# A change to a kernel

A Trainium2 kernel in Tile. Each change is traced through the code before it is run; then its result is given, and at the end why.

## The inputs

From the reference program:

~~~python
D_MODEL = 1024
BATCH = 1
SEQ = 512
DEPTH = 1
NSA_HEADS = 8
NSA_KV_GROUPS = 2
NSA_HEAD_DIM = 64
NSA_WIDTH = NSA_HEADS * NSA_HEAD_DIM
NSA_KV_WIDTH = NSA_KV_GROUPS * NSA_HEAD_DIM
CMP_LEN = 32
CMP_STRIDE = 16
CMP_HIDDEN = 256
SEL_BLOCK = 64
SEL_TOPN = 16
WINDOW = 512
Q_BLOCK = 128
ROPE_THETA = 500000.0
ROPE_DIM = NSA_HEAD_DIM // 4
RET_HEADS = 4
RET_QK_DIM = 128
RET_V_DIM = 256
RET_QK_WIDTH = RET_HEADS * RET_QK_DIM
RET_V_WIDTH = RET_HEADS * RET_V_DIM
RET_CHUNK = 128
RET_ROPE_BASE = 10000.0
RMS_EPS = 1e-6
GN_EPS = 1e-6
PROJ_SIZES = (
    NSA_WIDTH,
    NSA_KV_WIDTH,
    NSA_KV_WIDTH,
    NSA_KV_WIDTH,
    NSA_KV_WIDTH,
    NSA_KV_WIDTH,
    NSA_KV_WIDTH,
    NSA_HEADS * 3,
    NSA_WIDTH,
    RET_QK_WIDTH,
    RET_QK_WIDTH,
    RET_V_WIDTH,
    RET_V_WIDTH,
    D_MODEL,
    D_MODEL,
)
PROJ_TOTAL = sum(PROJ_SIZES)
D_MIX = 2 * D_MODEL
ATTN_WIDTH = D_MIX // 2
SB_HEAD_DIM = 64
SB_HEADS = ATTN_WIDTH // SB_HEAD_DIM
SB_BLOCK = 128
def setup_inputs(seed=0):
    out = dict(first_inputs(seed))
    for name, value in second_inputs(seed + 1).items():
        if name != "x":
            out[name + "_2"] = value
    return out
def setup_inputs(seed=0):
    import zlib
    import numpy as np
    out = dict(_drawn_inputs(seed))
    spreads = {}
    factors = {'b_nsa_gate': 7.661,
     'cmp_pe_k': 8.0,
     'cmp_pe_v': 8.0,
     'ffn1_pre_g_2': 5.284,
     'ffn1_post_g_2': 7.416,
     'mix_pre_g_2': 3.578,
     'conv_b_2': 4.508,
     'd_skip_2': 24.848,
     'ssd_norm_g_2': 6.818,
     'attn_norm_g_2': 7.096,
     'mix_post_g_2': 4.838,
     'xa_pre_g_2': 5.901,
     'mem_g_2': 3.881,
     'xa_post_g_2': 23.727,
     'ffn2_pre_g_2': 105.152,
     'ffn2_post_g_2': 198.532}
    for name, (base, spread) in spreads.items():
        noise = np.random.default_rng([zlib.crc32(name.encode()), seed]).standard_normal(out[name].shape)
        drawn = base * np.exp(spread * noise) if base else spread * noise
        out[name] = __import__('jax').numpy.asarray(drawn.astype(out[name].dtype))
    for name, factor in factors.items():
        out[name] = (out[name] * factor).astype(out[name].dtype)
    return out
~~~

## The kernel

This version passes the check below. Parts that the changes do not touch are left out, as marked.

~~~python
from contextlib import ExitStack
import concourse.bass as bass
import concourse.tile as tile
from concourse import mybir
from concourse._compat import with_exitstack
F32 = mybir.dt.float32
F32R = mybir.dt.float32r
AF = mybir.ActivationFunctionType
ALU = mybir.AluOpType
AX = mybir.AxisListType
PSUM = bass.MemoryType.PSUM
EPS = 1e-6
DELAY = 6500.0
TINY = 1.1754943508222875e-38
S = 512
NT = 4
D = 1024
DFF = 2816
C_ID, C_TRI, C_ALL = 0, 128, 256
B_NCOS, B_NSIN, B_RCOS, B_RSIN, B_DEC = 0, 64, 128, 640, 1152
B_CAUS = 1152 + 4 * 512
B_CMP, B_VALID, B_ALL = B_CAUS + 512, B_CAUS + 640, B_CAUS + 644
C_S = 16 + 4 * 128
@with_exitstack
def block_kernel(ctx, tc, A, out, upto=99):
    nc = tc.nc
    V, ACT, PE, POOL = nc.vector, nc.scalar, nc.tensor, nc.gpsimd
    def pool(name, bufs, space=None, stack=ctx):
        kw = {"space": space} if space is not None else {}
        return stack.enter_context(tc.tile_pool(name=name, bufs=bufs, reuse_waits="tile", **kw))
    constp = pool("const", 1)
    xp = pool("xp", 1)
    wp = pool("wp", 2)
    gp = pool("gp", 2)
    ap_ = pool("act", 1)
    sm = pool("sm", 6)
    hp = pool("hp", 2)
# ... lines 38 to 41 left out
    cst = constp.tile([128, C_ALL], F32, name="cst")
# ... lines 43 to 46 left out
    half = constp.tile([128, 16], F32, name="half")
    V.memset(half, -0.5)
    def bcast(src, n, tile_):
        nc.sync.dma_start(tile_, bass.AP(tensor=src.tensor, offset=src.offset, ap=[[0, 128], [1, n]]))
        return tile_
    def gain(name):
        g = gp.tile([128, D], F32, name="gain")
        src = A[name]
        return bcast(src if len(src.shape) == 1 else src[0], D, g)
    def rpow(v, mul, eps, n=1):
        a = sm.tile([128, 16], F32, name="rp_a", bufs=4)
        V.tensor_scalar(a[:, :n], v, mul, eps, op0=ALU.mult, op1=ALU.add)
        r = sm.tile([128, 16], F32, name="rp_r", bufs=4)
        POOL.tensor_tensor(r[:, :n], a[:, :n], half[:, :n], op=ALU.pow)
        return r[:, :n]
    def split(hi, lo, src, scale=None):
        if scale is None:
            ACT.activation(hi, src, AF.Copy)
            V.tensor_tensor(lo, src, hi.bitcast(F32), op=ALU.subtract)
        else:
            ACT.activation(hi, src, AF.Copy, scale=scale)
            V.scalar_tensor_tensor(lo, src, scale, hi.bitcast(F32), op0=ALU.mult, op1=ALU.subtract)
    def after(ins, *others):
        for o in others:
            tc.add_manual_dep(ins.ins, o.ins.name, mybir.DependencyInfo(mybir.DependencyClass.Sync, mybir.DependencyReason.DATA),
                              reason="one run of float32 products")
    def wraw(src, k0, nk, c0, w, raw=None):
        if raw is None:
            raw = wp.tile([128, 1024], F32, name="raw", bufs=3)
        rv = raw[:, :nk * w].rearrange("p (k c) -> p k c", k=nk)
        nc.sync.dma_start(rv, src[k0 * 128:(k0 + nk) * 128, c0:c0 + w].rearrange("(k p) c -> p k c", p=128))
        return raw, rv
    def wload(src, k0, nk, c0, w, slot=None):
        raw, _ = wraw(src, k0, nk, c0, w)
        n = nk * w
        hi, lo = slot() if slot else (wp.tile([128, 1024], F32R, name="whi"), wp.tile([128, 1024], F32R, name="wlo"))
        split(hi[:, :n], lo[:, :n], raw[:, :n])
        return (hi[:, :n].rearrange("p (k c) -> p k c", k=nk), lo[:, :n].rearrange("p (k c) -> p k c", k=nk))
    clock, pend = [0.0], []
    def tick(n):
        clock[0] += max(107.0, n * 0.42)
        while pend and pend[0][0] <= clock[0]:
            pend.pop(0)[1]()
    def later(delay, f):
        pend.append((clock[0] + delay, f))
    def flush():
        while pend:
            pend.pop(0)[1]()
    turn = {}
    def bank(of=(0, 1, 2, 3)):
        n = turn[of] = turn.get(of, -1) + 1
        return mmp.tile([128, 512], F32, name="mm", tag=f"mm{of[n % len(of)]}")
    def new_act():
        return (ap_.tile([128, NT, 8, 128], F32R, name="a_hi"), ap_.tile([128, NT, 8, 128], F32R, name="a_lo"))
    def act_get(pair, k0=0):
        hi, lo = pair
        def get(k, t0, t1):
            return hi[:, t0:t1, k - k0, :], lo[:, t0:t1, k - k0, :]
        return get
    def proj_T(src, c0, ncols, get, consume, K=8, nt=NT, splits=None, of=(0, 1, 2, 3)):
        first = True
        for cc in range(0, ncols, 256):
# ... lines 109 to 114 left out
            for kc in range(0, K, ks):
                nk = min(ks, K - kc)
                hi, lo = wload(src, kc, nk, c0 + cc, w)
                for si, (t0, t1) in enumerate(spl):
                    for j in range(nj):
                        wj = min(128, w - j * 128)
                        o = banks[j][:wj, t0 * 128:t1 * 128]
                        for k in range(nk):
                            xh, xl = get(kc + k, t0, t1)
                            wh, wl = hi[:, k, j * 128:j * 128 + wj], lo[:, k, j * 128:j * 128 + wj]
                            for n, (a, b) in enumerate(((wh, xh), (wh, xl), (wl, xh))):
                                PE.matmul(o, a, b, start=(kc + k == 0 and n == 0 and si == 0),
                                          stop=(kc + k == K - 1 and n == 2), skip_group_check=True)
                                tick((t1 - t0) * 128)
            for j in range(nj):
                consume(cc // 128 + j, banks[j][:min(128, w - j * 128), :nt * 128])
    def lead_T(groups, get, slots, splits=((0, 2), (2, 4))):
        hls = []
        for src, c0, _ in groups:
            hls.append([wload(src, kc, 4, c0, 256, slots.pop(0)) for kc in (0, 4)])
        banks = [[bank() for _ in range(2)] for _ in groups]
        for si, (t0, t1) in enumerate(splits):
            if si:
                flush()
            for g, (_, _, consume) in enumerate(groups):
                for kc in range(2):
                    hi, lo = hls[g][kc]
                    for j in range(2):
                        for k in range(4):
                            xh, xl = get(kc * 4 + k, t0, t1)
                            wh, wl = hi[:, k, j * 128:j * 128 + 128], lo[:, k, j * 128:j * 128 + 128]
                            for n, (a, b) in enumerate(((wh, xh), (wh, xl), (wl, xh))):
                                PE.matmul(banks[g][j][:, t0 * 128:t1 * 128], a, b, start=(kc + k + n + si == 0),
                                          stop=(kc == 1 and k == 3 and n == 2), skip_group_check=True)
                                tick((t1 - t0) * 128)
                if t1 == NT:
                    for j in range(2):
                        consume(j, banks[g][j])
    def proj_X(src, c0, w, get, consume, K=8, nt=NT, tail=1, kp=2, korder=None, between=None, slots=(), ready=None):
        banks = [bank() for _ in range(nt)]
        nch = (K + kp - 1) // kp
        ko = korder or list(range(K))
        def mms(t, ch, hl):
            for k in range(kp):
                kk = ch * kp + k
                if kk >= K:
                    continue
                xh, xl = get(ko[kk], t, t + 1)
                xh, xl = xh[:, 0, :], xl[:, 0, :]
                wh, wl = hl[0][:, k, :], hl[1][:, k, :]
                for n, (a, b) in enumerate(((xh, wh), (xl, wh), (xh, wl))):
                    PE.matmul(banks[t][:, :w], a, b, start=(kk == 0 and n == 0), stop=(kk == K - 1 and n == 2))
                    tick(w)
        for ch in range(nch - tail):
            hl = wload(src, ko[ch * kp], min(kp, K - ch * kp), c0, w)
            for t in range(nt):
                mms(t, ch, hl)
            if between:
                between(ch)
        slots = (None,) * (tail - len(slots)) + tuple(slots)
        last = ready or [(ch, wload(src, ko[ch * kp], min(kp, K - ch * kp), c0, w, slots[ch - nch])) for ch in range(nch - tail, nch)]
        for t in range(nt):
            for ch, hl in last:
                mms(t, ch, hl)
            consume(t, banks[t][:, :w])
        if between:
            between(nch - 1)
    def transpose_split(src, n, dst_pair, t, scale=None, k0=0, of=None):
        for q in range(0, n, 4):
            m = min(4, n - q)
            if of:
                tp = bank(of).rearrange("p (j q) -> p j q", j=4)
            else:
                tp = tpp.tile([128, 4, 128], F32, name="tp") if q else sp.tile([128, 4, 128], F32, name="s")
            for j in range(m):
                PE.transpose(tp[:, j], src[:, (q + j) // 4, (q + j) % 4 * 128:][:, :128], ident)
            split(dst_pair[0][:, t, k0 + q:k0 + q + m], dst_pair[1][:, t, k0 + q:k0 + q + m], tp[:, :m], scale)
    def halved(v):
        return v.rearrange("p (a b) -> p a b", b=512)
    def prenorm_tile(src, g, pair, t, h=None, delay=None):
        while len(pend) > 1:
            pend.pop(0)[1]()
        if h is None:
            h = halved(hp.tile([128, D], F32, name="h"))
        src, g = halved(src), halved(g)
        ss = sm.tile([128, 1], F32, name="ss")
        ACT.activation(h, src, AF.Square, accum_out=ss)
        r = rpow(ss, 1.0 / D, EPS)
        V.scalar_tensor_tensor(h, src, r, g, op0=ALU.mult, op1=ALU.mult)
        if delay is None:
            transpose_split(h, 8, pair, t)
        else:
            later(delay, lambda: transpose_split(h, 8, pair, t))
    def post_pre(src, K, get, g_post, half_scale, g_pre, fg, last=False, dst=None, korder=None, slots=(), tail=1, delay=DELAY):
        gpost = gain(g_post)
        gpre = None if last else gain(g_pre)
        x_sb = xb["x"]
        sss = [None] * NT
        pair = None if last else (dst() if dst else new_act())
        mul, eps = (4.0 / D, 4.0 * EPS) if half_scale else (1.0 / D, EPS)
        def evac(hf):
            def f(t, bank):
                fgt = fg[:, t if hf == 0 else NT + t % 2]
                ss = sm.tile([128, 2], F32, name=f"pss{t}", bufs=1) if hf == 0 else sss[t]
                sss[t] = ss
                ACT.activation(fgt, bank, AF.Square, accum_out=ss[:, hf:hf + 1])
                V.tensor_tensor(fgt, bank, gpost[:, hf * 512:(hf + 1) * 512], op=ALU.mult)
                if hf == 1:
                    s2 = sm.tile([128, 1], F32, name="s2")
                    V.tensor_tensor(s2, ss[:, 0:1], ss[:, 1:2], op=ALU.add)
                    r = rpow(s2, mul, eps)
                    for q in range(2):
                        xs = x_sb[:, t, q * 512:(q + 1) * 512]
                        V.scalar_tensor_tensor(xs, fg[:, t if q == 0 else NT + t % 2], r, xs, op0=ALU.mult, op1=ALU.add)
                        if last:
                            nc.sync.dma_start(out[0].rearrange("(t p) d -> p t d", p=128)[:, t, q * 512:(q + 1) * 512], xs)
                    if not last:
                        prenorm_tile(x_sb[:, t], gpre, pair, t, None, delay)
            return f
        for hf in range(2):
            proj_X(src, hf * 512, 512, get, evac(hf), K=K, korder=korder, tail=max(tail, len(slots)) if hf else 1, slots=slots if hf else ())
        if delay is None:
            flush()
        return pair
    def store_x():
        x_sb = xb["x"]
        for t in range(NT):
            nc.sync.dma_start(out[0].rearrange("(t p) d -> p t d", p=128)[:, t], x_sb[:, t])
    PAIRS = ((0, 0), (0, 1), (1, 0))
    def first_block():
        st = ExitStack()
        cb = pool("cb", 1, stack=st)
        l1 = pool("l1", 1, stack=st)
# ... lines 248 to 250 left out
        x0 = xp.tile([128, NT, D], F32, name="x_in", tag="x")
        w_in = A["w_in"]
        pair = new_act()
        hs = l1.tile([128, NT, D], F32, name="hs", tag="s3")
        spare = l1.tile([128, 4, 1024], F32R, name="wsl", tag="s1")
        kv_w = []
        for t, slot in enumerate((None, None, lambda: (spare[:, 0], spare[:, 1]), lambda: (spare[:, 2], spare[:, 3]))):
            nc.sync.dma_start(x0[:, t], x2d[:, t])
            if t == 0:
                g0 = gain("norm_pre")
                nc.sync.dma_start(cst, A["c_a"])
            prenorm_tile(x0[:, t], g0, pair, t, halved(hs[:, t]))
            kv_w.append((t, wload(w_in, 2 * t, 2, 512, 512, slot)))
        get = act_get(pair)
        cb_t = cb.tile([128, B_ALL], F32, name="cb_t")
        nc.sync.dma_start(cb_t[:, :B_RCOS], A["c_b"][:, :B_RCOS])
        ncos = cb_t[:, B_NCOS:B_NCOS + 64].rearrange("p (t d) -> p t d", t=4)
        nsin = cb_t[:, B_NSIN:B_NSIN + 64].rearrange("p (t d) -> p t d", t=4)
# ... lines 269 to 273 left out
        bg = cb.tile([128, 24], F32, name="bg")
        bcast(A["b_nsa_gate"], 24, bg)
        qS = l1.tile([128, 8, 512], F32R, name="qS", tag="s1")
        kAB = l1.tile([128, 2, 2, 2, 512], F32R, name="kAB", tag="s2")
        kA, kB = kAB[:, 0], kAB[:, 1]
        vv = n1.tile([128, NT, 2, 128], F32, name="vv")
        kvT = n1.tile([128, 4, 256], F32, name="kvT")
        gate = n1.tile([128, NT, 24], F32, name="gate")
        zn = n1.tile([128, 4, 512], F32, name="zn")
        def rope(xv, nh, t):
            c = ncos[:, t:t + 1, :].to_broadcast([128, nh, 16])
            a = l2.tile([128, 8, 16], F32, name="rp1", bufs=1)
            b = l2.tile([128, 8, 16], F32, name="rp2", bufs=1)
            V.tensor_tensor(a[:, :nh], xv[:, :, 0:16], c, op=ALU.mult)
            V.tensor_tensor(b[:, :nh, 0:8], xv[:, :, 8:16], nsin[:, t:t + 1, 0:8].to_broadcast([128, nh, 8]), op=ALU.mult)
            V.tensor_tensor(b[:, :nh, 8:16], xv[:, :, 0:8], nsin[:, t:t + 1, 8:16].to_broadcast([128, nh, 8]), op=ALU.mult)
            V.tensor_tensor(xv[:, :, 0:16], a[:, :nh], b[:, :nh], op=ALU.add)
        def doubled(xv, nh):
            d = l2.tile([128, 8, 2, 64], F32, name="dbl", tag="p")
            V.tensor_copy(d[:, :nh], xv[:, :, None, :].to_broadcast([128, nh, 2, 64]))
            for q in range(0, nh, 4):
                m = min(4, nh - q)
                tp = tpp.tile([128, 4, 128], F32, name="tp")
                for j in range(m):
                    PE.transpose(tp[:, j], d[:, q + j].rearrange("p a b -> p (a b)"), ident)
                yield q, m, tp
        def kpair(br, g, t, src):
            hi, lo = kA[:, br, g, t * 128:(t + 1) * 128], kB[:, br, g, t * 128:(t + 1) * 128]
            split(hi, lo, src)
        def ev_kv(t, bank):
            kv = l2.tile([128, 8, 64], F32, name="kvt", tag="ta")
# ... lines 305 to 316 left out
        def ev_kw(t, bank):
            kv = l2.tile([128, 8, 64], F32, name="kvt", tag="ta")
            ACT.activation(kv[:, 0:2].rearrange("p a b -> p (a b)"), bank[:, 0:128], AF.Copy)
            ACT.activation(vv[:, t, 1], bank[:, 128:256], AF.Copy)
            V.tensor_tensor(gate[:, t], bank[:, 256:280], bg, op=ALU.add)
            rope(kv[:, 0:2], 2, t)
            for q, m, tp in doubled(kv[:, 0:2], 2):
                for g in range(2):
                    kpair(1, g, t, tp[:, g])
        def ev_q(t, bank):
            qt = l2.tile([128, 8, 64], F32, name="qt", tag="ta")
            ACT.activation(qt.rearrange("p a b -> p (a b)"), bank, AF.Copy, scale=-0.125)
            rope(qt, 8, t)
            for q, m, tp in doubled(qt, 8):
                dst = qS[:, q:q + 4, t * 128:(t + 1) * 128]
                ACT.activation(dst, tp, AF.Copy)
                V.tensor_tensor(dst[64:128], tp[64:128], dst[64:128].bitcast(F32), op=ALU.subtract)
        proj_X(w_in, 512, 512, get, ev_kv, tail=4, ready=kv_w)
# ... lines 335 to 341 left out
        kcA = n1.tile([128, 2, 32], F32R, name="kcA")
        kcB = n1.tile([128, 2, 32], F32R, name="kcB")
        vcD = n1.tile([128, 2, 4, 64], F32, name="vcD")
        Rs, w2 = [], []
        for which in range(2):
            nm = "kv"[which]
            pe16 = n1.tile([16, 128], F32, name="pe16")
            nc.sync.dma_start(pe16, A[f"cmp_pe_{nm}"].rearrange("(j p) d -> j (p d)", p=2))
            w2d = n1.tile([128, 2, 2, 64], F32, name=f"w2{nm}")
# ... lines 351 to 353 left out
            tp = tpp.tile([128, 4, 128], F32, name="tp")
            PE.transpose(tp[:, 0, 0:16], pe16, ident[0:16, 0:16])
            pe2 = n1.tile([128, 16], F32, name=f"pe2{nm}")
            V.tensor_copy(pe2, tp[:, 0, 0:16])
            R = l2.tile([128, 16, 2, 32], F32, name=f"R{nm}", tag="pT")
# ... lines 359 to 364 left out
        hid = op_.tile([128, 512], F32, name="ob")[:, 0:256]
        w1t = l1.tile([128, 2, 2, 1024], F32, name="w1t", tag="s3")
        def hidden(ch):
            kc = ch * 4
            w1 = [wraw(A[f"cmp_w1_{nm}"], kc, 4, 0, 256, w1t[:, ch % 2, e])[1] for e, nm in enumerate("kv")]
            for k in range(4):
                for e in range(2):
                    PE.matmul(hid[64 * e:64 * e + 64], Rs[e][:, kc + k], w1[e][:, k], start=(kc + k == 0), stop=(kc + k == 15),
                              skip_group_check=True)
        proj_X(w_in, 0, 512, get, ev_q, between=hidden)
        h0 = l2.tile([128, 256], F32, name="h0", tag="ta")
        h1 = l2.tile([128, 256], F32, name="h1", tag="ta")
# ... lines 377 to 383 left out
        tp = tpp.tile([128, 4, 128], F32, name="tp")
        for k in range(2):
            PE.transpose(tp[:, k], h0[:, k * 128:(k + 1) * 128], ident)
        hT = n1.tile([128, 2, 64], F32, name="hT")
        V.tensor_copy(hT, tp[:, 0:2, 0:64])
        hr = n1.tile([128, 2, 2, 4, 32], F32, name="hr")
        for k in range(2):
            V.tensor_copy(hr[:, k], tp[:, k, 64:128].rearrange("p (a b) -> p a b", a=2)[:, :, None, :].to_broadcast([128, 2, 4, 32]))
        po = op_.tile([128, 512], F32, name="ob")
# ... lines 393 to 402 left out
        ns, held = [0], []
        def sbank():
            ns[0] += 1
            return bank((3,)) if ns[0] % 3 == 0 else sp.tile([128, 512], F32, name="s")
        def attention(qi):
# ... lines 408 to 414 left out
            pc = l2.tile([128, 8, 32], F32, name="pc", bufs=1)
            V.tensor_tensor(pc, s3, cmpm[:, qi:qi + 1].to_broadcast([128, 8, 32]), op=ALU.add)
            mn = l2.tile([128, 8], F32, name="mn")
# ... lines 418 to 420 left out
            c8 = l2.tile([128, 8], F32, name="c8")
# ... lines 422 to 426 left out
            tp = tpp.tile([128, 4, 128], F32, name="tp")
            for g in range(2):
                PE.transpose(tp[:, g], pc[:, g * 4:(g + 1) * 4].rearrange("p a b -> p (a b)"), ident)
            pTc = l2.tile([128, 2, 128], F32, name="pTc", bufs=1)
# ... lines 431 to 433 left out
            ob = op_.tile([128, 512], F32, name="ob").rearrange("p (a q) -> p a q", a=4)
            def compressed(*others):
                for a in range(4):
                    for e in range(2):
                        h = 2 * a + e
                        m = PE.matmul(ob[64 * e:64 * e + 64, a], vcD[:, h // 4, h % 4], pTc[:, h // 4], start=(a == 0), stop=False,
                                      skip_group_check=True)
                        if h == 0:
                            after(m, *others)
            held.append(compressed)
            nk = qi + 1
            W = nk * 128
            def values(br, a, pT):
                def f(*others):
                    g = a // 2
                    for j in range(nk):
                        for e in range(2):
                            m = PE.matmul(ob[64 * e:64 * e + 64, a], vv[:, j, br, g * 64:(g + 1) * 64], pT[:, e, j], start=False,
                                          stop=(br == 1 and j == nk - 1), skip_group_check=True)
                            if j + e == 0:
                                after(m, *others)
                    if br == 1 and a == 3:
                        zq = zn[:, :, qi * 128:(qi + 1) * 128]
                        V.tensor_tensor(zq, zq, ob, op=ALU.mult)
                return f
            for br in range(2):
                for a in range(4):
                    g = a // 2
                    p = l2.tile([128, 2, 512], F32, name="p")
                    pT = l2.tile([128, 2, 4, 128], F32, name="pT")
                    mn = sm.tile([128, 2], F32, name="mn2")
                    c2 = sm.tile([128, 2], F32, name="c2")
# ... lines 466 to 485 left out
                    for e in range(2):
                        if e == 0 or nk > 2:
                            tp = tpp.tile([128, 4, 128], F32, name="tp") if (e if nk > 2 else a % 2) else bank((2,)).rearrange("p (j q) -> p j q", j=4)
# ... lines 489 to 500 left out
        def ev_zn(j, bank):
            ACT.activation(zn[:, j], bank, AF.Tanh, scale=0.5)
            V.scalar_tensor_tensor(zn[:, j], zn[:, j], 1.0, bank, op0=ALU.add, op1=ALU.mult)
        attention(0)
        proj_T(w_in, 1304, 512, get, ev_zn, of=(0, 1))
# ... lines 506 to 508 left out
        qkr = l1.tile([128, 2, 4, 512], F32, name="qkr", tag="s3")
        qrT, krT = qkr[:, 0], qkr[:, 1]
        def ev_rot(dst):
            def f(j, bank):
                sw = l2.tile([128, 512], F32, name="ra", tag="ta")
                ACT.copy(sw[0:64], bank[64:128])
                ACT.copy(sw[64:128], bank[0:64])
                V.tensor_tensor(sw, sw, rsin, op=ALU.mult)
                V.tensor_tensor(dst[:, j], bank, rcos, op=ALU.mult)
                V.tensor_tensor(dst[:, j], dst[:, j], sw, op=ALU.add)
            return f
        proj_T(w_in, 1816, 512, get, ev_rot(qrT), of=(0, 1))
        proj_T(w_in, 2328, 512, get, ev_rot(krT), of=(0, 1))
        oaP = l1.tile([128, 2, NT, 4, 128], F32R, name="oaP", tag="s2")
# ... lines 523 to 528 left out
        zr = l1.tile([128, NT, 1024], F32, name="zr", tag="s1")
        def ev_zr(c):
            def f(t, bank):
                th = l2.tile([128, 512], F32, name="th")
                ACT.activation(th, bank, AF.Tanh, scale=0.5)
                V.scalar_tensor_tensor(zr[:, t, c * 512:(c + 1) * 512], th, 1.0, bank, op0=ALU.add, op1=ALU.mult)
            return f
        for c in range(2):
            proj_X(w_in, 3864 + c * 512, 512, get, ev_zr(c))
        vr = (xp.tile([128, NT, D], F32R, name="vr_hi", tag="x"), n2.tile([128, NT, D], F32R, name="vr_lo", tag="mb"))
        def ev_vr(c):
            def f(t, bank):
                split(*(v[:, t, c * 512:(c + 1) * 512] for v in vr), bank)
            return f
        for c in range(2):
            proj_X(w_in, 2840 + c * 512, 512, get, ev_vr(c))
        AO = [0, 512, 896, 1152]
        def retention(hp2):
            atts = []
            atl = n2.tile([128, 2, 1280], F32R, name="atl", tag="s4")
            for h in (2 * hp2, 2 * hp2 + 1):
                at = (n2.tile([128, 1280], F32R, name=f"att{h % 2}"), atl[:, h % 2])
                for j in range(NT):
                    W = 512 - 128 * j
                    sb = sp.tile([128, 512], F32, name="s")
                    PE.matmul(sb[:, :W], krT[:, h, j * 128:(j + 1) * 128], qrT[:, h, j * 128:], start=True, stop=True)
                    a = l2.tile([128, 512], F32, name="th")
# ... lines 556 to 558 left out
            for i in range(NT):
                ob = op_.tile([128, 512], F32, name="ob") if i % 2 else tpp.tile([128, 4, 128], F32, name="tp").rearrange("p a b -> p (a b)")
# ... lines 561 to 567 left out
                stt = l2.tile([128, 2, 6], F32, name="bst")
                mv = l2.tile([128, 2, 2], F32, name="bmv")
# ... lines 570 to 573 left out
                on = l2.tile([128, 2, 256], F32, name="on", tag="th")
# ... lines 575 to 580 left out
        ma = n2.tile([128, 8, 512], F32, name="ma", tag="s4")
        def ev_tanh(dst):
            def f(j, bank):
                ACT.activation(dst[:, j], bank, AF.Tanh, scale=0.5)
            return f
        mb = n2.tile([128, 8, 512], F32, name="mb")
        proj_T(w_in, 4888, 1024, get, ev_tanh(ma))
        proj_T(w_in, 5912, 1024, get, ev_tanh(mb))
        def ev_a(j, bank):
            V.scalar_tensor_tensor(ma[:, j], ma[:, j], 1.0, bank, op0=ALU.add, op1=ALU.mult)
# ... lines 591 to 594 left out
        mg = (l1.tile([128, NT, 8, 128], F32R, name="mg_hi", tag="s1"), l1.tile([128, NT, 8, 128], F32R, name="mg_lo", tag="s3"))
        def ev_b(j, bank):
            V.scalar_tensor_tensor(mb[:, j], mb[:, j], 1.0, bank, op0=ALU.add, op1=ALU.mult)
            V.tensor_tensor(mb[:, j], mb[:, j], ma[:, j], op=ALU.add)
            v = mb[:, j].rearrange("p (t q) -> p t q", t=NT)
            split(mg[0][:, :, j, :], mg[1][:, :, j, :], v, scale=0.5)
        proj_T(A["w_ret_o"], 0, 1024, act_get(obT), ev_b)
        xb["x"] = xp.tile([128, NT, D], F32, name="x_sb", tag="x")
        nc.sync.dma_start(xb["x"], x2d)
        fg = n2.tile([128, 6, 512], F32, name="fg", tag="s4")
        two = lambda a, b: lambda: (n2.tile([128, 1024], F32R, name="wsl", tag=a), n2.tile([128, 1024], F32R, name="wsl", tag=b))
        wmb = {}
        def of_mb(i):
            def f():
                if not wmb:
                    wmb[0] = n2.tile([128, 4, 1024], F32R, name="wmb", tag="mb")
                return wmb[0][:, 2 * i], wmb[0][:, 2 * i + 1]
            return f
# ... lines 613 to 615 left out
    def ffn(pair, n, nxt, last=False):
        st = ExitStack()
        l1 = pool(f"f{n}a", 1, stack=st)
        l2 = pool(f"f{n}b", 2, stack=st)
        get = act_get(pair)
        w_gu, w_dn = A[f"ffn{n}_w_gu_2"][0], A[f"ffn{n}_w_down_2"][0]
        KF = DFF // 128
        hid = [[l1.tile([128, 2, 512], F32R, name=f"hid_{x}{f}") for x in ("hi", "lo")] for f in range(KF // 2)]
        sg = {}
        def ev_g(f0):
            def f(j, bank):
                s = l2.tile([128, 512], F32, name="sg")
                ACT.activation(s, bank, AF.Silu)
                sg[f0 + j] = s
            return f
        def ev_u(f0):
            def f(j, bank):
                s = sg.pop(f0 + j)
                V.tensor_tensor(s, s, bank, op=ALU.mult)
                split(hid[f0 // 2][0][:, j], hid[f0 // 2][1][:, j], s)
            return f
        def hget(k, t0, t1):
            return [x[:, k % 2, t0 * 128:t1 * 128].rearrange("p (t q) -> p t q", q=128) for x in hid[k // 2]]
        def slot(i):
            return lambda: [l1.tile([128, 1024], F32R, name="wsl", tag=f"hid_{x}{i}") for x in ("hi", "lo")]
# ... lines 641 to 644 left out
        fg = l1.tile([128, 6, 512], F32, name="fg")
# ... lines 646 to 648 left out
    def mixer(pair, st):
        l1 = pool("m1", 1, stack=st)
# ... lines 651 to 653 left out
        get = act_get(pair)
        w = A["w_in_2"][0]
        cw = d1.tile([68, 128], F32, name="cw")
# ... lines 657 to 659 left out
        tp = tpp.tile([128, 4, 128], F32, name="tp")
        PE.transpose(tp[:, 0, 0:68], cw, ident[0:68, 0:68])
        cwT = l1.tile([128, 68], F32, name="cwT")
        V.tensor_copy(cwT, tp[:, 0, 0:68])
        small = d1.tile([128, 3, 16], F32, name="small")
# ... lines 665 to 667 left out
        ones = l1.tile([128, 128], F32, name="ones")
        V.memset(ones, 1.0)
        cs_ = d1.tile([128, C_S], F32, name="cs_")
        nc.sync.dma_start(cs_, A["c_s"])
        own = cs_[0:64, 0:16]
        selR = d1.tile([128, 4, 128], F32R, name="selR")
        ACT.copy(selR, cs_[:, 16:].rearrange("p (c s) -> p c s", c=4))
        xsT = l1.tile([128, 8, 512], F32, name="xsT", tag="u1")
        bcT = d1.tile([128, 4, 512], F32, name="bcT")
        def ev_conv(j, bank):
            acc = d2.tile([128, 512], F32, name="cacc", tag="t2a")
            ACT.activation(acc, bank, AF.Identity, scale=cwT[:, 36 + j:37 + j], bias=cwT[:, 48 + j:49 + j])
            for k in (2, 1, 0):
                sh = 3 - k
                V.scalar_tensor_tensor(acc[:, sh:], bank[:, :512 - sh], cwT[:, k * 12 + j:k * 12 + j + 1], acc[:, sh:],
                                       op0=ALU.mult, op1=ALU.add)
            ACT.activation(xsT[:, j] if j < 8 else bcT[:, j - 8], acc, AF.Silu)
        wu2 = l1.tile([128, 4, 1024], F32R, name="wu2", tag="u2")
# ... lines 686 to 688 left out
        dtr = d1.tile([128, NT, 16], F32, name="dtr")
        w16 = d1.tile([128, 8, 32], F32R, name="w16")
# ... lines 691 to 697 left out
        dts = d2.tile([32, 512], F32, name="dts", tag="t2a")
        V.tensor_copy(dts, bk[:32])
        tp = tpp.tile([128, 4, 128], F32, name="tp")
# ... lines 701 to 704 left out
        def d64(name):
            return d1.tile([128, NT * 16], F32, name=name)
# ... lines 707 to 720 left out
        ea = d1.tile([128, 1, 16], F32, name="ea")
# ... lines 722 to 725 left out
        pa = op_.tile([128, 512], F32, name="ob")
# ... lines 727 to 736 left out
        tp = tpp.tile([128, 4, 128], F32, name="tp")
        PE.transpose(tp[0:64, 0], acs, ident)
        aTh, aTl = d1.tile([64, 1, 128], F32R, name="aTh"), d1.tile([64, 1, 128], F32R, name="aTl")
        split(aTh, aTl, tp[0:64, 0:1])
        rows = d1.tile([128, 16, 128], F32R, name="rows")
# ... lines 742 to 744 left out
        xtok = l1.tile([128, NT, D], F32, name="xtok", tag="u2")
        for c in range(NT):
            for q4 in range(2):
                tp = tpp.tile([128, 4, 128], F32, name="tp")
# ... lines 749 to 751 left out
        def per_head(v64, c, g):
            return v64[:, c * 16 + g * 8:c * 16 + g * 8 + 8][:, :, None].to_broadcast([128, 8, 64])
        gssd = gain("ssd_norm_g_2")
        H = [None, None]
        for c in range(NT):
            sl = slice(c * 128, (c + 1) * 128)
            xdt = d1.tile([128, 2, 8, 64], F32, name="xdt")
            xdec = d1.tile([128, 2, 8, 64], F32, name="xdec")
# ... lines 760 to 764 left out
            tp = tpp.tile([128, 4, 128], F32, name="tp")
# ... lines 766 to 769 left out
            bcb = d2.tile([128, 4, 128], F32, name="bcb")
            ACT.copy(bcb[:, 0:2], tp[:, 0:2])
            V.tensor_tensor(bcb[:, 2:4], tp[:, 2:4], tri[:, None, :].to_broadcast([128, 2, 128]), op=ALU.mult)
            for g in range(2):
                yd = op_.tile([128, 512], F32, name="ob")
                for hq in range(2):
                    h0 = g * 8 + hq * 4
                    sb = sp.tile([128, 512], F32, name="s")
                    s3 = sb.rearrange("p (a b) -> p a b", a=4)
                    PE.matmul(s3, selR[:, c], rows[:, h0:h0 + 4], start=True, stop=True)
                    E = d2.tile([128, 4, 128], F32, name="E", tag="t2a")
# ... lines 781 to 791 left out
                if c > 0:
                    yo = op_.tile([128, 512], F32, name="ob")
                    PE.matmul(yo, bcT[:, 2 + g, sl], H[g].rearrange("p h d -> p (h d)"), start=True, stop=True)
                    tm = d1.tile([128, 512], F32, name="ytm")
                    V.tensor_tensor(tm.rearrange("p (h d) -> p h d", h=8), yo.rearrange("p (h d) -> p h d", h=8), per_head(eacs, c, g), op=ALU.mult)
                    V.tensor_tensor(y, y, tm, op=ALU.add)
                if c < NT - 1:
                    stp = op_.tile([128, 512], F32, name="ob")
                    PE.matmul(stp, bcb[:, g], xdec[:, g].rearrange("p h d -> p (h d)"), start=True, stop=True)
                    Hn = H[g] or d1.tile([128, 8, 64], F32, name=f"H{g}")
# ... lines 802 to 807 left out
        vv = l1.tile([128, NT, D], F32, name="vv", tag="u1")
        vl = l1.tile([32, 128], F32, name="vl")
        V.memset(vl[0:8], 0.0)
        def ev_v(c):
            def f(t, bank):
                ACT.copy(vv[:, t, c * 512:(c + 1) * 512], bank)
            return f
        for c in range(2):
            proj_X(w, 2048 + c * 512, 512, get, ev_v(c))
        vb2 = d1.tile([128, 2, D], F32, name="vb2", tag="bcT")
        vb = [d1.tile([128, D], F32, name="vb0", tag="xdt"), d1.tile([128, D], F32, name="vb1", tag="xdec"), vb2[:, 0], vb2[:, 1]]
# ... lines 819 to 825 left out
        zs = l1.tile([128, NT, D], F32, name="zs", tag="u3")
        def ev_z(g):
            def f(t, bank):
                zsl = zs[:, t, g * 512:(g + 1) * 512]
                ACT.activation(zsl, bank, AF.Tanh, scale=0.5)
                V.scalar_tensor_tensor(zsl, zsl, 1.0, bank, op0=ALU.add, op1=ALU.mult)
                y = xtok[:, t, g * 512:(g + 1) * 512]
                V.tensor_tensor(zsl, zsl, y, op=ALU.mult)
                ss = sm.tile([128, 1], F32, name="ss")
                ACT.activation(y, zsl, AF.Square, accum_out=ss)
                r = rpow(ss, 1.0 / 512, 4.0 * EPS)
                V.scalar_tensor_tensor(zsl, zsl, r, gssd[:, g * 512:(g + 1) * 512], op0=ALU.mult, op1=ALU.mult)
            return f
        def spare():
            t = d1.tile([128, 2, 1024], F32R, name="wsl", tag="rows")
            return t[:, 0], t[:, 1]
# ... lines 842 to 845 left out
        tp = tpp.tile([128, 4, 128], F32, name="tp")
        PE.transpose(tp[:, 0, 0:32], vl, ident[0:32, 0:32])
        vlT = l1.tile([128, NT, 8], F32, name="vlT")
# ... lines 849 to 854 left out
        oaF = l1.tile([128, 8, 512], F32, name="oaF", tag="u2")
        tc.keep_in_program_order(ACT.preload_act_table_set("sigmoid_and_others"))
        own1 = a1.tile([128, 512], F32, name="own1")
        V.memset(own1[:, 0:384], 0.0)
        V.tensor_copy(own1[:, 384:512], tri)
        less1 = a1.tile([128, 1], F32, name="less1")
        V.memset(less1, -1.0)
        sq = a1.tile([128, 512], F32, name="sq")
        GROUPS = (((0, 0), (1, 128)), ((2, 0),), ((3, 0),))
        nb, held = [0], []
        def score_bank(p):
            nb[0] += 1
            return bank((2,)) if p < 7 and nb[0] % 3 == 0 else sp.tile([128, 512], F32, name="s")
        def values(p, segs, aTs, ob):
            def f(*others):
                pv = [(0, 0, 2, 0), (1, 1, 1, 2)] if len(segs) == 2 else [(segs[0][0], j, 1, j) for j in range(segs[0][0] + 1)]
                first = True
                for i, j, n, o in pv:
                    for e in range(2):
                        h = 2 * p + e
                        m = pe(PE.matmul(ob[64 * e:64 * e + 64, i * 128:(i + n) * 128], vv[:, j, h * 64:(h + 1) * 64], aTs[e][:, o:o + n],
                                         start=(i == 0), stop=(n == 2 or j == i), skip_group_check=True))
                        if first:
                            after(m, *others)
                            first = False
                if segs is GROUPS[-1]:
                    for i in range(NT):
                        sl = slice(i * 128, (i + 1) * 128)
                        ACT.activation(oaF[:, p, sl], ob[:, sl], AF.Identity, bias=vlT[:, i, p:p + 1])
                    if p == 0:
                        ACT.activation(sq, oaF[:, p], AF.Square)
                    else:
                        q2 = a1.tile([128, 512], F32, name="q2")
                        ACT.activation(q2, oaF[:, p], AF.Square)
                        V.tensor_tensor(sq, sq, q2, op=ALU.add)
            return f
        pinned = [True]
        def pe(m):
            return tc.keep_in_program_order(m) if pinned[0] else m
        QK = {}
        def projections():
            for p in range(8):
                Q = qk.tile([128, 2, 512], F32R, name="Q")
                K = [qk.tile([128, 2, 512], F32R, name=f"K{i}") for i in range(2)]
                QK[p] = Q, K
                for nm, c0, scale in (("q", 0, 0.125), ("k", 1024, None)):
                    hi = a1.tile([128, 512], F32R, name=f"{nm}h")
                    lo = a1.tile([128, 512], F32R, name=f"{nm}l")
                    wh, wl = wload(w, 0, 8, c0 + p * 128, 128)
                    o = bank((0, 1))
                    for k in range(8):
# ... lines 906 to 908 left out
                        if k == 7:
                            split(hi, lo, o, scale)
                            for r in range(2):
                                for e in range(2):
# ... lines 913 to 915 left out
                                    else:
                                        for i, x in enumerate((hi, lo)):
                                            nc.sync.dma_start(K[i][64 * r:64 * r + 64, e].bitcast(F32), x[rows].bitcast(F32))
                        yield
        stream = projections()
        def steps(n):
            for _ in range(n):
                next(stream, None)
        def score(p, segs, e):
            Q, K = QK[p]
            T = segs[-1][1] + (segs[-1][0] + 1) * 128
            sb = score_bank(p)
            first = True
            for i, off in segs:
                W = (i + 1) * 128
                for n, k in enumerate(K):
                    pe(PE.matmul(sb[:, off:off + W], Q[:, e, i * 128:(i + 1) * 128], k[:, e, :W], start=first, stop=(n == 1),
                                 skip_group_check=True))
                    first = False
            l = a2.tile([128, 512], F32, name="l", bufs=3)
            ACT.activation(l[:, :T], sb[:, :T], AF.Sigmoid, scale=-1.0)
            E = a2.tile([128, 512], F32, name="E", bufs=5)
            for off, W in (((0, 128), (128, 256)) if len(segs) == 2 else ((0, T),)):
                rev = slice(off + W - 1, (off - 1) if off else None, -1)
                last = V.tensor_tensor_scan(E[:, rev], l[:, rev], own1[:, 511:(511 - W) if W < 512 else None:-1], 1.0,
                                            op0=ALU.mult, op1=ALU.max)
            return E, last
        def turned(p, segs, Es, last):
            n = segs[-1][1] // 128 + segs[-1][0] + 1
            own, rest = (slice(0, 3, 2), slice(1, 2)) if len(segs) == 2 else (slice(n - 1, n), slice(0, n - 1))
            aTs = []
            for e in range(2):
                tp = tpp.tile([128, 4, 128], F32, name="tp") if e == 0 or p == 7 else bank((3,)).rearrange("p (j q) -> p j q", j=4)
                for j in range(n):
                    m = pe(PE.transpose(tp[:, j], Es[e][:, j * 128:(j + 1) * 128], ident))
                    if e + j == 0 and not pinned[0]:
                        after(m, last)
                aT = a2.tile([128, 4, 128], F32, name="aT", bufs=4)
                (V.tensor_copy if e else ACT.copy)(aT[:, rest], tp[:, rest])
# ... lines 955 to 959 left out
            if held:
                held.pop()(*(() if pinned[0] else (last,)))
            if segs is GROUPS[0]:
                obs[0] = op_.tile([128, 512], F32, name="ob")
# ... lines 964 to 966 left out
        ORDER = "sss.s..Rs.sR...R.........".replace(" ", "")
# ... lines 968 to 980 left out
        held.pop()()
        osT = new_act()
        for t in range(NT):
            transpose_split(halved(zs[:, t]), 8, osT, t, of=(0, 1))
        sb = sp.tile([128, 512], F32, name="s")
        PE.matmul(sb, ones, sq, start=True, stop=True)
        att.close()
        rstd = l1.tile([128, 3, 512], F32, name="rstd", tag="u3")
# ... lines 989 to 994 left out
        V.scalar_tensor_tensor(r0, r1, 1.5, r0, op0=ALU.add, op1=ALU.mult)
        x1 = pool("mx1", 1, stack=st)
        oaT = (x1.tile([128, NT, 8, 128], F32R, name="oat_hi", tag="v1"), x1.tile([128, NT, 8, 128], F32R, name="oat_lo", tag="v2"))
        for k in range(8):
            V.scalar_tensor_tensor(oaF[:, k], oaF[:, k], cwT[:, 60 + k:61 + k], r0, op0=ALU.mult, op1=ALU.mult)
            split(oaT[0][:, :, k], oaT[1][:, :, k], oaF[:, k].rearrange("p (t q) -> p t q", t=NT))
        memT = (x1.tile([128, 2, 8, 128], F32R, name="memT_hi"), x1.tile([128, 2, 8, 128], F32R, name="memT_lo"))
        gm = gain("mem_g_2")
        for t in range(2):
            mt = wp.tile([128, 1024], F32, name="raw", bufs=3)
            nc.sync.dma_start(mt, A["mem_2"][0, t * 128:(t + 1) * 128, :])
            prenorm_tile(mt, gm, memT, t)
        fg = l1.tile([128, 6, 512], F32, name="fg", tag="u2")
        tails = [lambda: [x1.tile([128, 1024], F32R, name=f"wsl{i}") for i in range(2)]]
        g1, g2 = act_get(osT), act_get(oaT, 8)
        wo = A["w_out_2"][0]
        order = list(range(8, 16)) + list(range(8))
        return l1, x1, memT, post_pre(wo, 16, lambda k, t0, t1: g1(k - 8, t0, t1) if k >= 8 else g2(k + 8, t0, t1), "mix_post_g_2", False,
                                "xa_pre_g_2", fg, dst=lambda: (l1.tile([128, NT, 8, 128], F32R, name="xh_hi", tag="u1"),
                                                               l1.tile([128, NT, 8, 128], F32R, name="xh_lo", tag="u3")), korder=order, slots=tails, tail=3)
    def memory(memT, x1):
        kT = ap_.tile([128, 2, 8, 256], F32R, name="kT", tag="a_hi")
        vm = ap_.tile([128, 2, 2, D], F32R, name="vm", tag="a_lo")
        gmT = act_get(memT)
        def ev_k(j, bank):
            split(kT[:, 0, j], kT[:, 1, j], bank)
        def ev_v(c):
            def f(t, bank):
                split(*(vm[:, i, t, c * 512:(c + 1) * 512] for i in range(2)), bank)
            return f
        wkv = A["xa_wkv_2"][0]
        proj_T(wkv, 0, 1024, gmT, ev_k, nt=2)
        for c in range(2):
            proj_X(wkv, 1024 + c * 512, 512, gmT, ev_v(c), nt=2)
        return kT, vm
    def cross(pair, l1, x1, kT, vm, st):
        get = act_get(pair)
        flush()
        qT = [x1.tile([128, 8, 512], F32R, name="qT", tag=f"v{i}") for i in (1, 2)]
        PTh = l1.tile([128, 4, 2, 512], F32R, name="PTh", tag="u2")
        PTl = []
        def ev_q(j, bank):
            split(qT[0][:, j], qT[1][:, j], bank, 1.0 / 16)
        oT = (l1.tile([128, NT, 8, 128], F32R, name="xo_hi", tag="u1"), l1.tile([128, NT, 8, 128], F32R, name="xo_lo", tag="u3"))
        proj_T(A["xa_wq_2"][0], 0, 512, get, ev_q)
        for hq in range(2):
            for qi in range(NT):
                sb = sp.tile([128, 512], F32, name="s")
# ... lines 1043 to 1049 left out
                nm = sm.tile([128, 2], F32, name="nm2")
                V.tensor_reduce(nm, s3, axis=AX.X, op=ALU.max, negate=True)
                p = x1.tile([128, 2, 256], F32, name="px", tag=f"wsl{qi % 2}")
                sums = sm.tile([128, 2], F32, name="sx")
# ... lines 1054 to 1058 left out
                tp = tpp.tile([128, 4, 128], F32, name="tp")
# ... lines 1060 to 1062 left out
                if qi == 0:
                    PTl.append(x1.tile([128, 2, 2, 512], F32R, name="PTl", tag=("memT_hi", "memT_lo")[hq]))
# ... lines 1065 to 1068 left out
            for h in (hq * 2, hq * 2 + 1):
                for e in range(2):
                    ob = op_.tile([128, 512], F32, name="ob")
# ... lines 1072 to 1076 left out
        fg = l1.tile([128, 6, 512], F32, name="fg", tag="u2")
        wpt = {}
        def of(tag, i):
            def f():
                if tag not in wpt:
                    wpt[tag] = x1.tile([128, 4, 1024], F32R, name="wpt", tag=tag)
                return wpt[tag][:, 2 * i], wpt[tag][:, 2 * i + 1]
            return f
        return post_pre(A["xa_wo_2"][0], 8, act_get(oT), "xa_post_g_2", False, "ffn2_pre_g_2", fg,
                        slots=[of("v1", 0), of("v1", 1), of("v2", 0), of("v2", 1)])
    pair = first_block()
    if upto == 1:
        return store_x()
    pair = ffn(pair, 1, "mix_pre_g_2")
    if upto == 2:
        return store_x()
    st = ExitStack()
    l1, x1, memT, pair = mixer(pair, st)
    if upto == 3:
        st.close()
        return store_x()
    kT, vm = memory(memT, x1)
    pair = cross(pair, l1, x1, kT, vm, st)
# ... lines 1100 to 1102 left out
    ffn(pair, 2, None, last=True)
_INS = ['x', 'norm_pre', 'w_in', 'b_nsa_gate', 'cmp_pe_k', 'cmp_w1_k', 'cmp_w2_k', 'cmp_pe_v', 'cmp_w1_v', 'cmp_w2_v',
# ... lines 1105 to 1108 left out
_OUTS = [((1, 512, 1024), 'float32')]
# ... lines 1110 to 1124 left out
    def angles(inv):
        ang = (pos[:, None] * inv[None, :]).astype(f32)
        return np.cos(ang).astype(f32), np.sin(ang).astype(f32)
# ... lines 1128 to 1142 left out
def kernel(**inputs):
# ... lines 1144 to 1152 left out
    for name, a in given.items():
        arrays[f"in_{name}_dram"] = a
        args[name] = nc.dram_tensor(f"in_{name}_dram", a.shape, _mybir.dt.from_np(a.dtype), kind="ExternalInput").ap()
    o = nc.dram_tensor("out_0_dram", _OUTS[0][0], _mybir.dt.float32, kind="ExternalOutput").ap()
# ... lines 1157 to 1161 left out
~~~

## The check

Each version is built for the chip and then run in the instruction-level simulator with its race detector on. The run must end, and the outputs must be finite and agree with the reference within bounds. A version can fail by a data race, a semaphore race, a deadlock, NaN or inf, wrong values, a read of memory that it has not written, or a refusal by the build. The simulator fills memory that was never written with NaN and refuses most reads of bytes that still belong to an earlier tile. Tile gives a tile its slot at its first write; tiles of one tag take their slots in the order in which the code first writes them, while other ready work may be reordered; a deadlock over slots is found when the kernel is built.

## Change 1, to the kernel above

~~~diff
--- before.py
+++ after.py
@@ -205,12 +205,13 @@
             transpose_split(h, 8, pair, t)
         else:
             later(delay, lambda: transpose_split(h, 8, pair, t))
-    def post_pre(src, K, get, g_post, half_scale, g_pre, fg, last=False, dst=None, korder=None, slots=(), tail=1, delay=DELAY):
+    def post_pre(src, K, get, g_post, half_scale, g_pre, fg, last=False, dst=None, korder=None, slots=(), tail=1, delay=DELAY, between=None):
         gpost = gain(g_post)
-        gpre = None if last else gain(g_pre)
+        late = between is not None
+        gpre = None if last or late else gain(g_pre)
         x_sb = xb["x"]
         sss = [None] * NT
-        pair = None if last else (dst() if dst else new_act())
+        pair = None if last or late else (dst() if dst else new_act())
         mul, eps = (4.0 / D, 4.0 * EPS) if half_scale else (1.0 / D, EPS)
         def evac(hf):
             def f(t, bank):
@@ -232,7 +233,10 @@
                         prenorm_tile(x_sb[:, t], gpre, pair, t, None, delay)
             return f
         for hf in range(2):
-            proj_X(src, hf * 512, 512, get, evac(hf), K=K, korder=korder, tail=max(tail, len(slots)) if hf else 1, slots=slots if hf else ())
+            if hf and late:
+                gpre, pair = gain(g_pre), dst()
+            proj_X(src, hf * 512, 512, get, evac(hf), K=K, korder=korder, tail=max(tail, len(slots)) if hf else 1, slots=slots if hf else (),
+                   between=None if hf else between)
         if delay is None:
             flush()
         return pair
@@ -995,23 +999,34 @@
         V.scalar_tensor_tensor(r0, r1, 1.5, r0, op0=ALU.add, op1=ALU.mult)
         x1 = pool("mx1", 1, stack=st)
         oaT = (x1.tile([128, NT, 8, 128], F32R, name="oat_hi", tag="v1"), x1.tile([128, NT, 8, 128], F32R, name="oat_lo", tag="v2"))
-        for k in range(8):
+        memT = (x1.tile([128, 2, 8, 128], F32R, name="memT_hi"), x1.tile([128, 2, 8, 128], F32R, name="memT_lo"))
+        def scaled(k):
             V.scalar_tensor_tensor(oaF[:, k], oaF[:, k], cwT[:, 60 + k:61 + k], r0, op0=ALU.mult, op1=ALU.mult)
             split(oaT[0][:, :, k], oaT[1][:, :, k], oaF[:, k].rearrange("p (t q) -> p t q", t=NT))
-        memT = (x1.tile([128, 2, 8, 128], F32R, name="memT_hi"), x1.tile([128, 2, 8, 128], F32R, name="memT_lo"))
-        gm = gain("mem_g_2")
-        for t in range(2):
-            mt = wp.tile([128, 1024], F32, name="raw", bufs=3)
-            nc.sync.dma_start(mt, A["mem_2"][0, t * 128:(t + 1) * 128, :])
-            prenorm_tile(mt, gm, memT, t)
-        fg = l1.tile([128, 6, 512], F32, name="fg", tag="u2")
+        def between(ch):
+            for k in ((0, 1, 2), (3, 4, 5), (6, 7))[ch] if ch < 3 else ():
+                scaled(k)
+            if ch == 3:
+                gm = gain("mem_g_2")
+                for t in range(2):
+                    mt = wp.tile([128, 1024], F32, name="raw", bufs=3)
+                    nc.sync.dma_start(mt, A["mem_2"][0, t * 128:(t + 1) * 128, :])
+                    prenorm_tile(mt, gm, memT, t)
+        class Late:
+            t = None
+            def __getitem__(self, i):
+                if self.t is None:
+                    self.t = l1.tile([128, 6, 512], F32, name="fg", tag="u2")
+                return self.t[i]
+        fg = Late()
         tails = [lambda: [x1.tile([128, 1024], F32R, name=f"wsl{i}") for i in range(2)]]
         g1, g2 = act_get(osT), act_get(oaT, 8)
         wo = A["w_out_2"][0]
         order = list(range(8, 16)) + list(range(8))
         return l1, x1, memT, post_pre(wo, 16, lambda k, t0, t1: g1(k - 8, t0, t1) if k >= 8 else g2(k + 8, t0, t1), "mix_post_g_2", False,
                                 "xa_pre_g_2", fg, dst=lambda: (l1.tile([128, NT, 8, 128], F32R, name="xh_hi", tag="u1"),
-                                                               l1.tile([128, NT, 8, 128], F32R, name="xh_lo", tag="u3")), korder=order, slots=tails, tail=3)
+                                                               l1.tile([128, NT, 8, 128], F32R, name="xh_lo", tag="u3")), korder=order, slots=tails, tail=3,
+                                between=between)
     def memory(memT, x1):
         kT = ap_.tile([128, 2, 8, 256], F32R, name="kT", tag="a_hi")
         vm = ap_.tile([128, 2, 2, D], F32R, name="vm", tag="a_lo")
~~~

### Trace

1. The diff, in its order.
 - `post_pre` gains `between`; `late` is true only where it is given. Under `late`, `gain(g_pre)` (pool `gp`, tag `gain`, two slots) and `dst()` (tags `u1`, `u3`) are not called at entry.
 - Before the second `proj_X` (hf = 1) `gpre, pair = gain(g_pre), dst()` runs; `between` is passed to the first `proj_X` only.
 - In `mixer`, `memT` is made earlier. The scaling of `oaF` into `oaT` becomes `scaled(k)`, called from `between(ch)` for ch 0 to 2. The `mem_2` loads, norms and transposes move to ch 3 (tags `raw`, `h`, `ss`, `rp_a`, `rp_r`, `tp`, `s`, `gain`).
 - `fg` becomes a `Late` object that makes the `u2` tile at its first index.

2. Does `between` run before its results are read? For hf = 0, `K=16`, `kp=2` give `nch` = 8. The tail argument is `max(tail, len(slots)) if hf else 1`, so 1, and `for ch in range(nch - tail)` runs ch 0 to 6, with `between(ch)` after each chunk's matmuls. `order` is 8..15, then 0..7. Chunk 0 uses ko 8 and 9, chunk 3 uses 14 and 15: these go through `g1(k - 8)`, which is `osT`. Chunk 4 uses ko 0 and 1 through `g2(k + 8)`, and `act_get(oaT, 8)` subtracts 8, so `oaT` columns 0 and 1.
 By then `between(0)` has written k = 0, 1, 2, `between(1)` 3, 4, 5 and `between(2)` 6, 7. Chunk 7, the tail, reads columns 6 and 7. Every column is written earlier in the traced program than its first read, and Tile records the read after write. Writers and readers name the same slices: `oaT[0][:, :, k]` against `hi[:, t0:t1, k - k0, :]`.

3. Is the index into the tuple of three safe, and the last call? `((0, 1, 2), (3, 4, 5), (6, 7))[ch] if ch < 3 else ()` evaluates the index only when ch < 3. `between(nch - 1)` is `between(7)`, which does nothing. `between(3)` runs once. hf = 1 has `between=None`, so nothing is scaled twice. `scaled` works in place on `oaF[:, k]`, so a second call would have been wrong; the count is one per k.

4. Tag `u2`: `oaF` occupies it until the last `scaled`, and `fg` shares it. The first index of `fg` is in `evac(0)`, at `fgt = fg[:, t if hf == 0 else NT + t % 2]`, reached from `consume(0, ...)` after chunk 7. That is after `between(2)`, the last access to `oaF`. `Late.__getitem__` receives the tuple (slice, int) and hands it to the tile; `self.t` then lives on the instance, so hf = 1 finds the same tile. Its columns 0 to 3 are written at hf = 0 and read at hf = 1; columns 4 and 5 are written at hf = 1 before their read. Closed.

5. Tags `u1` and `u3`: `xh_lo` takes `u3`, which held `rstd`. Do the late `scaled` calls still read `r0`? They do, up to ch 2. `dst()` now comes after hf = 0 is traced, and the first write is in hf = 1's delayed transposes, so the `rstd` readers precede it. `u1` held `vv`, whose last readers were the attention's `values`, all before `osT`. Where `r0` lies exactly is partly in left-out lines; it was read after `x1` opened before the change too, and nothing in the new stretch reuses `u3` or closes a pool.

6. Does the closure see the new `gpre` and `pair`? Both are locals of `post_pre` that `f` reads when called; the only use is under `if hf == 1`, by which time they are rebound. `return pair` gives the value from `dst()`. The other callers have `late` false and go the old way.

7. Slots of `gain`, two in number. The tiles in written order are now `gssd`, `gpost`, `gm`, `gpre`. `gpost` takes the slot that the previous `gpre` left; `gm` takes that of `gssd`, whose last reader is `ev_z`, long before. At hf = 1, `gpost` is live until the last `evac`, so can `gpre` get a slot? If slots went strictly in turn, `gpre` would want the slot of `gpost`, whose readers at t = 1 to 3 follow readers of `gpre` at t = 0 in the code. Tile takes slots from a free pool instead, and `gm` is free once the two `V.scalar_tensor_tensor(h, src, r, g, ...)` of the memory norm have run. Those depend on `mt`, whose DMAs stand earlier on the sync queue than that of `gpre`, and on nothing from hf = 1. There is no cycle. At most two gains are live together.

8. The memory norm in the middle of open accumulation. `proj_X` holds four `mm` banks from chunk 0. `prenorm_tile(mt, gm, memT, t)` has `delay=None`, so `transpose_split` runs with `of=None` and takes `sp` for q = 0 and `tpp` for q = 4, neither of them an `mm` tag. The Trainium skill's PSUM page says that a clear of the written bits covers the bank of the output and only that bank, so the open groups keep their partial sums. The `s` tile made for `PE.matmul(sb, ones, sq)` is finished before `r0` exists. Closed.

9. `raw` has three slots: two `mt` tiles join the weight loads. Each weight `raw` is released after its `split`, and each `mt` after its Square and product; neither waits on a later chunk. `whi`/`wlo` have two slots, and chunk 4's split waits for chunk 2's matmuls, which need only `osT`. `h` has two slots; its transposes are issued on TensorE after chunk 3 and do not depend on chunk 4. `while len(pend) > 1` can only issue leftovers. No wait points backwards.

10. Legality and names. The moved instructions have the same operands and engines as before. `memT` is defined before `between`, and `cwT`, `r0`, `oaF`, `oaT` before `scaled`. `memT` is complete at ch 3, before `memory` reads it. No new tile adds bytes; only times move.

11. Weighing: no read precedes its write, and each shared tag changes hands after its last reader. The riskiest new access is the write of `gpre` while `gpost` is live with two slots; the release of `gm` under free-pool allocation closes it. The second is `fg` over `oaF`, closed by the late creation. The forecast is a pass, with the remaining doubt on slot allocation.

Verdict before the run: it passes the check (chance of passing: 84 in 100).

### Result

The version passed the check. It also gave the right result on a Trainium2 chip.

## Why change 1 passed

A near version deadlocked:

~~~text
DeadlockException: Deadlock detected!
Tile gain_10816 (needed by I-10817, InstDMACopy from kernel.py::50) is waiting for a slot of tag 'gain' (without tag= or offset=, a tile's tag is its name) of pool 'gp' (bufs=2); all of that tag's slots are held by gain_10662, gain_10664.
Tile h_11198 (needed by I-11200, InstActivation from kernel.py::201) is waiting for a slot of tag 'h' (without tag= or offset=, a tile's tag is its name) of pool 'hp' (bufs=2); all of that tag's slots are held by h_10820, h_10844.
[cut]
~~~

From that version to this one:

~~~diff
--- before.py
+++ after.py
@@ -208,8 +208,9 @@
     def post_pre(src, K, get, g_post, half_scale, g_pre, fg, last=False, dst=None, korder=None, slots=(), tail=1, delay=DELAY, between=None):
         gpost = gain(g_post)
-        gpre = None if last else gain(g_pre)
+        late = between is not None
+        gpre = None if last or late else gain(g_pre)
         x_sb = xb["x"]
         sss = [None] * NT
-        pair = None if last else (dst() if dst else new_act())
+        pair = None if last or late else (dst() if dst else new_act())
         mul, eps = (4.0 / D, 4.0 * EPS) if half_scale else (1.0 / D, EPS)
         def evac(hf):
@@ -233,4 +234,6 @@
             return f
         for hf in range(2):
+            if hf and late:
+                gpre, pair = gain(g_pre), dst()
             proj_X(src, hf * 512, 512, get, evac(hf), K=K, korder=korder, tail=max(tail, len(slots)) if hf else 1, slots=slots if hf else (),
                    between=None if hf else between)
@@ -1010,5 +1013,11 @@
                     nc.sync.dma_start(mt, A["mem_2"][0, t * 128:(t + 1) * 128, :])
                     prenorm_tile(mt, gm, memT, t)
-        fg = l1.tile([128, 6, 512], F32, name="fg", tag="u2")
+        class Late:
+            t = None
+            def __getitem__(self, i):
+                if self.t is None:
+                    self.t = l1.tile([128, 6, 512], F32, name="fg", tag="u2")
+                return self.t[i]
+        fg = Late()
         tails = [lambda: [x1.tile([128, 1024], F32R, name=f"wsl{i}") for i in range(2)]]
         g1, g2 = act_get(osT), act_get(oaT, 8)
~~~

The easiest place to break was tag `gain` of pool `gp`, with two slots. The line that keeps it right is `gpre, pair = gain(g_pre), dst()` under `if hf and late:`. The first writes then run `gpost`, `gm`, `gpre`, and `gm` has had its last reader traced in `between(3)` before `gpre` is asked for.

The near version shows what this prevents. It kept `gpre = None if last else gain(g_pre)` at entry, so `gpost` and `gpre` were both held when `between(3)` called `gain("mem_g_2")`. Its message says that `gain_10816` waits while `gain_10662` and `gain_10664` hold all the slots; likely these are `gm`, `gpost` and `gpre`. Both holders are read only in `evac`: `gpost` from the end of hf = 0 on, `gpre` in hf = 1. Those consumers come after chunk 3 in the code. The message's second wait, `h_11198` behind `h_10820` and `h_10844`, fits this: likely the two memory norms hold `h` without their gain, and a norm of hf = 1, whose product would read `gpre`, waits for `h`.

The same diff moves `dst()` to hf = 1 and makes `fg` on first index, so the `tile()` calls on `u1`, `u3` and `u2` also come later. Their first writes, at which Tile gives the slots, stand where they stood, and the part of the message shown names none of those tags. A version with these moves alone was not run.

The trace in hindsight. Step 7 decided it: it listed `gssd`, `gpost`, `gm`, `gpre` and found at most two gains needed together, with `gm` released by readers that do not depend on hf = 1. That gives the pass its real reason. Step 4 closed the other deferred tile, `fg` over `oaF`, by the first index after `between(2)`. One reason is false: step 11 says that the late creation closes `fg` over `oaF`, but Tile gives the slot at the first write, and that write in `evac(0)` comes after `between(2)` with or without `Late`. Step 7 also leaned on free-pool allocation against strict turns; the pass agrees with it, and the message speaks of slots held, not of a turn. Step 5 rested partly on left-out lines for where `r0` lies; the pass settles that doubt for the build and simulator, and the chip gave the right result.

To carry over. When work that needs a tile of a tag is moved into the middle of a loop, count the tiles of that tag held there whose last readers come later in the code; if they fill `bufs`, the new tile gets a slot only if some of those readers can run without it, directly or through another tag such as `h`.
